# A change to a kernel

A Trainium2 kernel in raw Bass. Each change is traced through the code before it is run; then its result is given, and at the end why.

## The inputs

From the reference program:

~~~python
D_MODEL = 1024
BATCH = 1
SEQ = 256
DEPTH = 2
GRID_W = 64
CTX_LEN = 256
N_MIXERS = 4
HEAD_DIM = 64
ATTN_SCALE = HEAD_DIM ** -0.5
ROPE_THETA = 10000.0
NORM_EPS = 1e-6
Q_BLOCK = 128
N_MOD = 6
DA_HEADS = D_MODEL // (2 * HEAD_DIM)
NA_HEADS = D_MODEL // HEAD_DIM
NA_ROWS_MAX = 8
NA_COLS = 16
LRU_WIDTH = D_MODEL
LRU_BLOCK = 256
LRU_BLOCKS = LRU_WIDTH // LRU_BLOCK
LRU_CONV = 4
LRU_C = 8.0
GQA_Q_HEADS = D_MODEL // HEAD_DIM
GQA_KV_HEADS = GQA_Q_HEADS // 4
D_FF = 4 * D_MODEL
N_FOX = 6
N_DSA = 5
N_SB = 5
N_IDX_HEADS = 8
IDX_DIM = 64
TOPK_MAX = 256
N_MEM = 256
N_CA_HEADS = 4
CA_HEAD_DIM = 128
D_FF_2 = 2816
N_BRANCH = 3
HALF_STEP = 0.5
FGATE_BIAS_OFFSET = 3.0
FOX_W = N_FOX * HEAD_DIM
DSA_W = N_DSA * HEAD_DIM
SB_W = N_SB * HEAD_DIM
CA_W = N_CA_HEADS * CA_HEAD_DIM
IN_SPLITS = (3 * FOX_W, N_FOX, 3 * DSA_W, N_IDX_HEADS * IDX_DIM, IDX_DIM, N_IDX_HEADS, 3 * SB_W, N_BRANCH * D_MODEL)
_drawn_inputs = setup_inputs
def setup_inputs(seed=0):
    out = dict(first_inputs(seed))
    for name, value in second_inputs(seed + 1).items():
        if name != "x":
            out[name + "_2"] = value
    return out
def setup_inputs(seed=0):
    import zlib
    import numpy as np
    out = dict(_drawn_inputs(seed))
    spreads = {}
    factors = {'norm1_g': 6.374,
     'norm2_g': 3.005,
     'a_q_norm_g': 8.0,
     'a_k_norm_g': 8.0,
     'a_lambda_q1': 4.54,
     'a_lambda_k1': 5.833,
     'a_lambda_q2': 4.504,
     'a_lambda_k2': 5.464,
     'a_subln_g': 5.749,
     'b_q_norm_g': 8.0,
     'b_k_norm_g': 8.0,
     'b_rpb': 8.0,
     'ffn1_norm_2': 4.157,
     'mix_norm_2': 2.883,
     'b_fgate_2': 49.704,
     'ca_norm_2': 8.0,
     'mem_norm_2': 8.0,
     'ffn2_norm_2': 5.457,
     'final_norm_2': 7.895}
    for name, (base, spread) in spreads.items():
        noise = np.random.default_rng([zlib.crc32(name.encode()), seed]).standard_normal(out[name].shape)
        drawn = base * np.exp(spread * noise) if base else spread * noise
        out[name] = jnp.asarray(drawn.astype(out[name].dtype))
    for name, factor in factors.items():
        out[name] = (out[name] * factor).astype(out[name].dtype)
    return out
~~~

## The kernel

This version passes the check below. Parts that the changes do not touch are left out, as marked.

~~~python
import math
from contextlib import ExitStack
import numpy as np
import concourse.bass as bass
from concourse import mybir
F32 = mybir.dt.float32
F32R = mybir.dt.float32r
I32 = mybir.dt.int32
ALU = mybir.AluOpType
ACT = mybir.ActivationFunctionType
P = 128
D = 1024
KT = D // P
S = 256
CTX = slice(0, S)
LAT = slice(S, 2 * S)
ALL = slice(0, 2 * S)
DEPTH = 2
HEAD = 64
GRID_W = 64
FF1 = 4 * D
FF2 = 2816
# ... lines 23 to 55 left out
BANKS = 4
# ... lines 57 to 68 left out
def constant_pack():
# ... lines 70 to 111 left out
    half = HEAD // 2
# ... lines 113 to 116 left out
class Pool:
    def __init__(self, banks, full, free):
        self.banks, self.full, self.free = banks, full, free
        self.n, self.emptied, self.where = 0, 0, {}
    def take(self, key):
        assert key not in self.where, key
        t = self.where[key] = self.n
        self.n += 1
        return self.banks[t % BANKS]
    def taken(self):
        return max(0, self.n - BANKS + 1)
    def nth(self, key):
        return self.where[key] + 1
    def bank(self, key):
        t = self.where[key]
        assert t == self.emptied, (key, t, self.emptied)
        self.emptied += 1
        return self.banks[t % BANKS]
class Seen:
    def __init__(self):
        self.count = {}
    def more(self, sem, n=1):
        self.count[sem.name] = self.count.get(sem.name, 0) + n
        return self.count[sem.name]
# ... lines 141 to 147 left out
def head_norm(i, lag):
    h, rest = divmod(i - lag, 4)
    return h if rest == 0 and 0 <= h < DA_HEADS else None
def stick_step(i, lag):
    h, rest = divmod(i - lag, 2)
# ... lines 153 to 172 left out
def program(nc, I, out):
    ctx = ExitStack()
    with ctx:
        start = (nc.sbuf_base + 31) // 32 * 32
        here, where = [start], {}
        ctx.enter_context(nc.sbuf_tensor("arena", [P, ARENA // 4], F32))
        def over(name, shape, at, dt=F32):
            where[name] = at
            return nc.alloc_sbuf_tensor_at(name, shape, dt, offset=at)
        def place(name, shape, dt=F32):
            t = over(name, shape, here[0], dt)
            here[0] += (4 * int(np.prod(shape[1:])) + 31) // 32 * 32
            assert here[0] <= start + ARENA, name
            return t
        sems = {}
        def sem(name):
            sems[name] = ctx.enter_context(nc.semaphore(name))
            return sems[name]
# ... lines 191 to 196 stand in the diff
        HID1h = over("HID1h", [P, 2, CHUNK, 2 * S], where["BIG"], F32R)
# ... lines 198 to 203 stand in the diff
        con = place("con", [P, PACK.shape[1]])
        cols = place("cols", [P, N_ROWS])
        MOD = place("MOD", [P, DEPTH, N_MOD * KT, 2])
        AM = place("AM", [P, 2, KT, 2])
        gq = place("gq", [P, 6])
        lamt = place("lamt", [P, 8])
        bfg = place("bfg", [P, DEPTH, N_FOX])
        RS = place("RS", [P, 2 * S])
        RM = place("RM", [P, S])
        XQ = place("XQ", [P, 2, 2 * S])
        T12 = place("T12", [P, 2, S])
        T1, T2 = T12[:, 0, :], T12[:, 1, :]
        NT = T12[:, :, :].rearrange("p a b -> p (a b)")
        Lb = place("Lb", [P, 4, 512])
        Pb = place("Pb", [P, 6, 512])
        PT = place("PT", [P, 2, 512])
        TMP = place("TMP", [P, 2, 512])
        SQ = place("SQ", [P, 2, 512])
        RQ = place("RQ", [P, 2, 512])
        mx = place("mx", [P, 2, 4])
        nm = place("nm", [P, 2, 2])
        rs = place("rs", [P, 3, 2])
        rr = place("rr", [P, 3, 2])
        score = XQ
# ... lines 228 to 282 left out
        X_AT, MEM_AT = 8, 0
# ... lines 284 to 288 left out
        v_full, v_free = sem("v_full"), sem("v_free")
        A, V = Pool(pa, a_full, a_free), Pool(pv, v_full, v_free)
# ... lines 291 to 294 left out
        t_ready = sem("t_ready")
        hi_ready = sem("hi_ready")
        lo_ready = sem("lo_ready")
# ... lines 298 to 316 left out
        o_sq = sem("o_sq")
        lam_p = sem("lam_p")
        lam_e = sem("lam_e")
        pos_in = sem("pos_in")
        fb_ready = sem("fb_ready")
        ang_ok = sem("ang_ok")
# ... lines 323 to 328 stand in the diff
        z_dif = sem("z_dif")
        silu_ready = sem("silu_ready")
        log_ready = sem("log_ready")
        m_hi = sem("m_hi")
        m_ready = sem("m_ready")
# ... lines 334 to 342 left out
        def block_of(tiles, width, *parts, split=True):
            blocks.append((split, tiles, width, parts))
# ... lines 345 to 375 left out
        def ffn_weights(gu, down):
# ... lines 377 to 379 left out
            half = FF2 // 2
# ... lines 381 to 383 left out
        def head_out(w, heads, last=slice(0, HEAD)):
# ... lines 385 to 464 left out
        for name, key in (("norm1", "norm1_g"), ("norm2", "norm2_g"), ("bmod", "b_mod"), ("ffn1", "ffn1_norm_2"),
                          ("mix", "mix_norm_2"), ("ca", "ca_norm_2"), ("mem", "mem_norm_2"), ("ffn2", "ffn2_norm_2"),
                          ("subln", "a_subln_g")):
            put_rows(name, I[key].rearrange("l (k p) -> (l k) p", p=P))
        put_rows("final", I["final_norm_2"].rearrange("(k p) -> k p", p=P))
        for name, key in (("aq", "a_q_norm_g"), ("ak", "a_k_norm_g"), ("bq", "b_q_norm_g"), ("bk", "b_k_norm_g")):
# ... lines 471 to 479 left out
        def _(pe):
# ... lines 481 to 501 left out
                state["split"] += 1
                pe.wait_ge(w_split, 2 * (p + 1))
                return view(Wh[:, p % SPLIT, :], i), view(Wl[:, p % SPLIT, :], i)
            def used(pool, key, block=None):
                done[state["block"] if block is None else block] = (pool.full, pool.nth(key))
            def passes(o, a, b, first, last):
# ... lines 508 to 513 stand in the diff
                bank = pool.take(key)
                for i, (a, b) in enumerate(pairs):
                    if ready:
                        pe.wait_ge(lo_ready, seen.more(lo_ready))
                    m = passes(o(bank), a, b, i == 0, i == len(pairs) - 1)
                m.then_inc(pool.full, 1)
            def group(pool, key, o, pairs):
                if pool.taken():
                    pe.wait_ge(pool.free, pool.taken())
                bank = pool.take(key)
                for i, (a, b, ready) in enumerate(pairs):
                    if ready is not None:
                        ready()
                    last = i == len(pairs) - 1
                    mm(o(bank), a, b, i == 0, last, pool.full if last else None)
            def ht(cols_):
                return lambda k: (HTh[:, k, cols_], HTl[:, k, cols_])
            def hx(k):
                return quarter(HTh, X_AT + k), quarter(HTl, X_AT + k)
            def quarters(at, rows=lambda k: slice(0, P)):
                return lambda k: (quarter(HTh, at(k))[rows(k), :], quarter(HTl, at(k))[rows(k), :])
            def linear(pool, key, n0, offsets, x, N, ready=False, rows=lambda k: slice(0, P), tile_ready=lo_ready):
                wh, wl = split_slot()
                tiles = wh.shape[1]
                def weight(k, c):
                    return wh[rows(k), k, c:c + P], wl[rows(k), k, c:c + P]
# ... lines 540 to 546 left out
            def side_by_side(keys, N, tiles, weight, x, tile_ready=lo_ready):
                banks = []
                for pool, key in keys:
                    if pool.taken():
                        pe.wait_ge(pool.free, pool.taken())
                    banks.append(pool.take(key))
                for k in range(tiles):
                    pe.wait_ge(tile_ready, seen.more(tile_ready))
                    for j, (pool, key) in enumerate(keys):
                        m = passes(banks[j][:, 0:N], weight(k, j), x(k), k == 0, k == tiles - 1)
                        if k == tiles - 1:
                            m.then_inc(pool.full, 1)
# ... lines 559 to 570 left out
            def norm(key, tcols):
                N = tcols.stop - tcols.start
                group(A, key, lambda b: b[:, 0:N],
                      [(C("ones")[:, 0:P], squares(k)[:, 0:N], lambda: pe.wait_ge(sq_ready, seen.more(sq_ready)))
                       for k in range(KT)])
            def turn_in(key, tok, tiles):
                for k in range(KT):
                    if V.taken():
                        pe.wait_ge(v_free, V.taken())
# ... lines 580 to 582 left out
            def turn_rows(key, rows):
                if V.taken():
                    pe.wait_ge(v_free, V.taken())
                n = rows.shape[0]
                m = nc.tensor.transpose(V.take(key)[:, 0:n], rows, C("ident")[0:n, 0:n])
                m.then_inc(v_full, 1)
            def condition_rows(pool, key):
                w = raw_slot()
                if pool.taken():
                    pe.wait_ge(pool.free, pool.taken())
# ... lines 593 to 599 left out
            def modulation(i):
# ... lines 601 to 612 left out
                if V.taken():
                    pe.wait_ge(v_free, V.taken())
# ... lines 615 to 619 left out
            def next_modulation(n):
                if n < LATER_MOD:
                    condition_rows(A, ("modr", n))
                if n:
                    pe.wait_ge(a_free, A.nth(("modr", n - 1)))
                    if A.taken():
                        pe.wait_ge(a_free, A.taken())
# ... lines 627 to 630 left out
            def attention(tag, kind, todo, scores, values, dv, o_rows, also=lambda i: None):
                for i in range(len(todo) + 3):
                    if i < len(todo):
                        for m in range(2 if kind == "diff" else 1):
                            pairs = scores(*todo[i], m)
                            if V.taken():
                                pe.wait_ge(v_free, V.taken())
                            b = V.take((tag, "S", i, m))
                            for j, (q, k, *where) in enumerate(pairs):
                                last = j == len(pairs) - 1
                                mm(b[:, where[0] if where else slice(0, todo[i][2])], q, k, j == 0, last,
                                   v_full if last else None)
                    if 0 <= i - 2 < len(todo):
# ... lines 644 to 646 left out
                        if A.taken():
                            pe.wait_ge(a_free, A.taken())
# ... lines 649 to 664 left out
            def near_attention(tag):
                for s in range(len(NEAR_STEPS) + 3):
                    if s < len(NEAR_STEPS):
                        pair, t = NEAR_STEPS[s]
                        for m in range(2):
                            if V.taken():
                                pe.wait_ge(v_free, V.taken())
                            mm(V.take((tag, "S", s, m))[:, 0:512], Qn[sub(m), pair, t * P:(t + 1) * P],
                               Ka[sub(m), pair, 0:512], True, True, v_full)
                    if 0 <= s - 2 < len(NEAR_STEPS):
                        for m in range(2):
                            pe.wait_ge(pn_ready, seen.more(pn_ready))
                            if A.taken():
                                pe.wait_ge(a_free, A.taken())
# ... lines 679 to 682 left out
                    if s >= 3:
                        pair, t = NEAR_STEPS[s - 3]
                        pe.wait_ge(a_free, A.nth((tag, "T", s - 3, 1)))
                        if V.taken():
                            pe.wait_ge(v_free, V.taken())
# ... lines 688 to 694 left out
            def first_layer(i):
# ... lines 696 to 701 left out
                for j in range(order + 2):
                    if j < order:
                        if j % 2 == 0:
                            wh, wl = split_slot()
# ... lines 706 to 708 left out
                        def weight(k, f):
                            return wh[:, k, f * P:(f + 1) * P], wl[:, k, f * P:(f + 1) * P]
# ... lines 711 to 752 left out
                else:
# ... lines 754 to 757 left out
                    N, tc = S, LAT
# ... lines 759 to 761 left out
                norm(("n2", i), tc)
                for c in range(FF1 // P // CHUNK + 1):
# ... lines 764 to 766 left out
                    if i == DEPTH - 1 and c == MEMORY_CHUNK + 1:
                        norm(("nm",), CTX)
# ... lines 769 to 771 left out
                    if c:
                        pe.wait_ge(lo_ready, seen.more(lo_ready, CHUNK))
                        hid = (c - 1) % 2
                        for half in range(2):
                            linear(V, ("dn", i, c - 1), 4 * half, (0, P, 2 * P, 3 * P),
                                   lambda k: (HID1h[:, hid, k, 0:N], HID1l[:, hid, k, 0:N]), N)
            def ffn(l, which):
                tag = ("f", l, which)
                for j in range(FF2 // P):
                    wh, wl = split_slot()
# ... lines 782 to 792 stand in the diff
                half = FF2 // P // 2
                for n in range(KT):
                    if V.taken():
                        pe.wait_ge(v_free, V.taken())
                    b = V.take(((tag, "dn"), n))
                    for r in range(2):
                        wh, wl = split_slot()
                        for k in range(half):
# ... lines 801 to 808 stand in the diff
                            done[state["block"]] = (w_used, state["used"])
                        else:
                            m.then_inc(v_full, 1)
                            used(V, ((tag, "dn"), n))
            def section_pairs(tag):
                for j, offsets in enumerate(((0, P), (0, HEAD), (0, P))):
                    linear(A, (tag, "qk"), 2 * j, offsets, hx, S)
# ... lines 816 to 821 left out
            def mixer(l):
                norm(("mix", l), LAT)
                for n in range(3):
                    linear(A, ("fqk", l), 2 * n, (0, P), hx, S, n == 0)
# ... lines 826 to 829 left out
                for n in range(2):
                    linear(A, (("iq", l), "qk"), 2 * n, (0, P), hx, S)
                wh, wl = split_slot()
                group3(A, (("ik", l), 0), lambda b: b[:, 0:S], [((wh[:, k, 0:P], wl[:, k, 0:P]), hx(k)) for k in range(KT)])
# ... lines 834 to 840 left out
                for j, offsets in enumerate(((0, P), (0, HEAD), (0, P))):
                    linear(A, (("sb", l), "qk"), 2 * j, offsets, hx, S)
                    if j == 0:
                        pe.wait_ge(f_ready, seen.more(f_ready))
                        if V.taken():
                            pe.wait_ge(v_free, V.taken())
# ... lines 847 to 860 left out
                def gate(j):
                    if j % 2 == 0:
                        gate_weights[:] = split_slot()
                    wh, wl = gate_weights
# ... lines 865 to 887 left out
                def stick(step_):
                    h = stick_step(step_, 0)
                    if h is not None:
                        if V.taken():
                            pe.wait_ge(v_free, V.taken())
# ... lines 893 to 897 left out
                    if h is not None:
                        pe.wait_ge(z_one, seen.more(z_one))
                        l1 = Z[:, h % 3, :]
                        if V.taken():
                            pe.wait_ge(v_free, V.taken())
# ... lines 903 to 962 left out
            for t in range(2):
                for half in range(2):
                    if A.taken():
                        pe.wait_ge(a_free, A.taken())
# ... lines 967 to 971 left out
        def _(act):
            seen = Seen()
            steps = [0]
            def step(ins):
                steps[0] += 1
                ins.then_inc(act_step, 1)
                act.wait_ge(act_step, steps[0])
            qn_base = [0]
            prepared = [0]
            def prepare():
                p = prepared[0]
                if p == len(splits):
                    return
                prepared[0] += 1
                i = splits[p]
                act.wait_ge(w_ready[i % RING], loaded(i))
                if p >= SPLIT:
                    full, value = done[splits[p - SPLIT]]
                    act.wait_ge(full, value)
                for runs in halves_of(i):
                    for rows, a, b in runs:
                        ins = nc.scalar.activation(Wh[rows, p % SPLIT, a:b], ring[rows, i % RING, a:b], ACT.Copy)
                    ins.then_inc(w_hi, 1)
            def rounded(hi, t):
                act.wait_ge(t_ready, seen.more(t_ready))
                nc.scalar.activation(hi, t, ACT.Copy).then_inc(hi_ready, 1)
            def square(k, tcols, source):
                act.wait_ge(v_free, V.nth(source))
                nc.scalar.activation(squares(k)[:, 0:tcols.stop - tcols.start], XT[:, k, tcols], ACT.Square).then_inc(sq_ready, 1)
# ... lines 1001 to 1016 left out
            def shifted(shift, tcols, layer):
                for k in range(KT):
                    act.wait_ge(t_ready, seen.more(t_ready))
# ... lines 1020 to 1023 left out
            def norm(key, tcols, root, shift=None, mean=XQ[:, 0, :], split=False, layer=0):
                N = tcols.stop - tcols.start
                act.wait_ge(a_full, A.nth(key))
                b = A.bank(key)
                inverse_root(root[:, 0:N], mean[:, 0:N], b[:, 0:N], D)
                if shift is not None:
                    shifted(shift, tcols, layer)
                elif split:
                    for k in range(KT):
                        rounded(quarter(HTh, X_AT + k), TMP[:, k % 2, 0:S])
# ... lines 1034 to 1078 left out
            def first_layer(i):
# ... lines 1080 to 1119 left out
                if i == 0:
                    todo = units("diff")
                    def head_norms(step_):
                        h = head_norm(step_, 7)
                        if h is not None:
                            act.wait_ge(v_free, V.nth((("att", i), "O", 4 * h + 3)))
                            nc.scalar.activation(SQ[:, h % 2, :], Oa[:, h, :], ACT.Square).then_inc(o_sq, 1)
# ... lines 1127 to 1153 left out
                for c in range(FF1 // P // CHUNK + 1):
                    if i == DEPTH - 1 and c == MEMORY_CHUNK + 1:
                        for k in range(KT):
                            square(k, CTX, ("m", k))
                        norm(("nm",), CTX, RM, None, SQ[:, 0, :])
                    if c < FF1 // P // CHUNK:
                        if c >= 2:
                            act.wait_ge(v_full, V.nth((("dn", i, c - 2), KT - 1)))
                        for j in range(CHUNK):
                            copy((("up", i), c * CHUNK + j), XQ[:, j % 2, 0:N], lambda b: b[:, 0:N], 1.0, ACT.Relu)
                            if j % 2:
                                prepare()
                            rounded(HID1h[:, c % 2, j, 0:N], TMP[:, j % 2, 0:N])
                    if c == FF1 // P // CHUNK and i == DEPTH - 1:
                        scaled_block(("dn", i, c - 1))
                    elif c:
                        for half in range(2):
                            if c == FF1 // P // CHUNK:
                                square_block(("dn", i, c - 1), half, 4, ALL)
                            else:
                                prepare()
            def scaled(k):
                rounded(quarter(HTh, X_AT + k), TMP[:, k % 2, 0:S])
            def scaled_block(key):
                log_exp_table()
                for k in range(KT):
                    scaled(k)
                    square(k, LAT, (key, k))
                    if k % 4 == 3:
# ... lines 1183 to 1198 stand in the diff
                        square_block((tag, "dn"), n, 1, LAT)
                    return
                for n in range(KT):
                    prepare()
                    if n:
                        scaled(n - 1)
                        square(n - 1, LAT, ((tag, "dn"), n - 1))
# ... lines 1206 to 1209 left out
                square(KT - 1, LAT, ((tag, "dn"), KT - 1))
            def index(l, n):
                for t, h in index_steps(n):
# ... lines 1213 to 1215 left out
                    b = A.bank(("ix", l, t, h))
                    if i >= 2:
                        act.wait_ge(ix_used, l * 2 * N_IDX + i - 1)
                    nc.scalar.activation(TMP[:, i % 2, 0:nk], b[:, 0:nk], ACT.Relu).then_inc(a_free, 1)
            def pairs_of(key, dst, scale=lambda j: 1.0, func=ACT.Copy):
                for j, x in enumerate(dst):
# ... lines 1222 to 1224 left out
            def section_values(key, dst, cut_, after=lambda n: None):
# ... lines 1226 to 1230 left out
                for t in range(2):
# ... lines 1232 to 1236 left out
                    nc.scalar.activation(dst[:, t, 256:], b[:, cut_:cut_ + n], ACT.Copy).then_inc(a_free, 1)
# ... lines 1238 to 1241 left out
            def mixer(l):
# ... lines 1243 to 1262 left out
                def stick(step_):
# ... lines 1264 to 1271 left out
                    if h is not None:
                        act.wait_ge(v_free, V.nth(("za", l, h)))
                        nc.scalar.activation(TMP[:, h % 2, :], ZL[:, h % 4, :], ACT.Exp).then_inc(z_exp, 1)
# ... lines 1275 to 1299 left out
                for n in range(KT):
                    act.wait_ge(t_ready, seen.more(t_ready))
                    nc.scalar.activation(quarter(HTh, M_AT[n]), TMP[:, n % 2, 0:S], ACT.Copy).then_inc(m_hi, 1)
# ... lines 1303 to 1330 left out
            act.wait_ge(v_full, V.nth("cond"))
            b = V.bank("cond")
            act.wait_ge(c_zero, 1)
            nc.scalar.activation(cT[:, :, 0], b[:, 0:KT], ACT.Silu).then_inc(c_ready, 1)
            act.wait_ge(c_ready, 1)
            nc.scalar.activation(cT[:, :, 1], b[:, KT:2 * KT], ACT.Silu).then_inc(v_free, 1)
# ... lines 1337 to 1351 left out
        def _(dve):
# ... lines 1353 to 1355 left out
            def step(ins):
                steps[0] += 1
                ins.then_inc(dve_step, 1)
                dve.wait_ge(dve_step, steps[0])
            def halves(tcols):
                return [(LAT, 0)] if tcols == LAT else [(CTX, 1), (LAT, 0)]
            def copy_in(key, dst, src, lo=None):
                dve.wait_ge(v_full, V.nth(key))
                b = V.bank(key)
                ins = v.tensor_copy(dst, src(b))
                if lo is not None:
                    step(ins)
                    ins = v.tensor_tensor(lo, src(b), dst.bitcast(F32), ALU.subtract)
                ins.then_inc(v_free, 1)
            prepared = [0]
            def prepare():
                p = prepared[0]
                if p == len(splits):
                    return
                prepared[0] += 1
                i = splits[p]
                for half, runs in enumerate(halves_of(i)):
                    dve.wait_ge(w_hi, 2 * p + half + 1)
                    for rows, a, b in runs:
                        ins = v.tensor_tensor(Wl[rows, p % SPLIT, a:b], ring[rows, i % RING, a:b],
                                              Wh[rows, p % SPLIT, a:b].bitcast(F32), ALU.subtract)
                    ins.then_inc(w_split, 1)
            def rest(hi, lo, t):
                dve.wait_ge(hi_ready, seen.more(hi_ready))
                v.tensor_tensor(lo, t, hi.bitcast(F32), ALU.subtract).then_inc(lo_ready, 1)
                dve.wait_ge(lo_ready, seen.more(lo_ready))
# ... lines 1387 to 1404 left out
            def modulation():
# ... lines 1406 to 1414 left out
                dve.wait_ge(v_full, V.nth(("mod", 0)))
# ... lines 1416 to 1418 left out
                v.tensor_tensor(MOD[:, 0, 0:n, 1], b[:, 1:2 * n:2], col("bmod", 0, n), ALU.add).then_inc(v_free, 1)
# ... lines 1420 to 1433 left out
            def normed(terms, shift):
                for k in range(KT + 1):
                    if k < KT:
                        for half, gain, r in terms:
                            ins = v.scalar_tensor_tensor(TMP[:, k % 2, half], XT[:, k, half], gain(k), r, ALU.mult, ALU.mult)
                        ins.then_inc(t_ready, 1)
                    if k:
                        j = k - 1
                        dve.wait_ge(hi_ready, seen.more(hi_ready))
                        for half, _, _ in terms:
                            t, hi = TMP[:, j % 2, half], HTh[:, j, half].bitcast(F32)
                            ins = v.scalar_tensor_tensor(HTl[:, j, half], t, shift(j, half), hi, ALU.add, ALU.subtract)
                        ins.then_inc(lo_ready, 1)
                        dve.wait_ge(lo_ready, seen.more(lo_ready))
# ... lines 1448 to 1453 left out
            def normed_quarters(tcols, gain, r, at, tiles=range(KT)):
                for k in range(tiles.start, tiles.stop + 1):
                    if k < tiles.stop:
                        v.scalar_tensor_tensor(TMP[:, k % 2, 0:S], XT[:, k, tcols], gain(k), r, ALU.mult, ALU.mult).then_inc(t_ready, 1)
                    if k > tiles.start:
                        rest(quarter(HTh, at + k - 1), quarter(HTl, at + k - 1), TMP[:, (k - 1) % 2, 0:S])
            def norm(key, name, k0):
                root(key, RS, S)
                normed_quarters(LAT, lambda k: col(name, k0 + k), RS[:, 0:S], X_AT)
            def residual_gated(keys, i, gate, tcols, per_block, tiles=range(KT)):
                for k in tiles:
                    dve.wait_ge(v_full, V.nth(keys(k)))
                    b = V.bank(keys(k))
                    for half, w in halves(tcols):
                        at = half.start - tcols.start
                        m = v.scalar_tensor_tensor(XT[:, k, half], b[:, at:at + S], MOD[:, i, gate * KT + k, w:w + 1],
                                                   XT[:, k, half], ALU.mult, ALU.add)
# ... lines 1471 to 1473 left out
            def residual(keys, factor, tiles=range(KT), per_block=0):
                for k in tiles:
                    dve.wait_ge(v_full, V.nth(keys(k)))
                    b = V.bank(keys(k))
                    v.scalar_tensor_tensor(XT[:, k, LAT], b[:, 0:S], factor, XT[:, k, LAT],
# ... lines 1479 to 1484 stand in the diff
            def attention(tag, kind, todo, mask, scale, o_dst, also=lambda i: None):
                maps = 2 if kind == "diff" else 1
                for i in range(len(todo) + 3):
                    if i < len(todo):
                        n = todo[i][2]
                        for m in range(maps):
                            key = (tag, "S", i, m)
                            dve.wait_ge(v_full, V.nth(key))
                            b = V.bank(key)
                            v.tensor_tensor_reduce(Lb[:, i % 2 * 2 + m, 0:n], b[:, 0:n], mask(*todo[i]), -scale, -NEG,
                                                   ALU.add, ALU.min, nm[:, i % 2, m:m + 1]).then_inc(v_free, 1)
                    if 0 <= i - 1 < len(todo):
# ... lines 1497 to 1499 left out
                        step(v.reciprocal(rr[:, u % 3, 0:maps], rs[:, u % 3, 0:maps]))
                        p0 = Pb[:, u % 3 * 2, 0:n]
                        if maps == 1:
                            v.tensor_scalar(p0, p0, rr[:, u % 3, 0:1], None, ALU.mult).then_inc(pn_ready, 1)
                        else:
                            step(v.tensor_tensor(rr[:, u % 3, 1:2], rr[:, u % 3, 1:2], lamt[:, 5:6], ALU.mult))
                            step(v.tensor_scalar(p0, p0, rr[:, u % 3, 0:1], None, ALU.mult))
                            v.scalar_tensor_tensor(p0, Pb[:, u % 3 * 2 + 1, 0:n], rr[:, u % 3, 1:2], p0,
                                                   ALU.mult, ALU.add).then_inc(pn_ready, 1)
# ... lines 1509 to 1515 left out
            def near_attention(tag):
                for s in range(len(NEAR_STEPS) + 3):
                    if s < len(NEAR_STEPS):
# ... lines 1519 to 1521 left out
                        for m in range(2):
                            h = 2 * pair + m
                            key = (tag, "S", s, m)
                            at, first = s % 2 * 2 + m, mx[:, s % 2, m:m + 1]
                            dve.wait_ge(v_full, V.nth(key))
# ... lines 1527 to 1529 left out
                            v.tensor_tensor_reduce(Lb[:, at, LAT], b[:, LAT], bias[h // 4][:, t, h % 4, :], -1.0, first,
                                                   ALU.add, ALU.min, nm[:, s % 2, m:m + 1]).then_inc(v_free, 1)
# ... lines 1532 to 1544 left out
            def rotated(x, m, key, cos, sin):
                step(v.tensor_tensor(T1[0:m, :], x, cos[0:m, :], ALU.mult))
                dve.wait_ge(v_full, V.nth(key))
                b = V.bank(key)
                v.tensor_tensor(T2[0:m, :], b[0:m, 0:S], sin[0:m, :], ALU.mult).then_inc(v_free, 1)
                dve.wait_ge(v_free, V.nth(key))
                v.tensor_tensor(x, T1[0:m, :], T2[0:m, :], ALU.add).then_inc(q_ready, 1)
                dve.wait_ge(q_ready, seen.more(q_ready))
            def first_layer(i):
# ... lines 1554 to 1560 left out
                for j in range(len(tiles) + 1):
                    if j < len(tiles):
# ... lines 1563 to 1570 left out
                        v.scalar_tensor_tensor(x[:, 0:n], x[:, 0:n], g, r, ALU.mult, ALU.mult).then_inc(qn_ready, 1)
# ... lines 1572 to 1576 left out
                if i == 0:
                    todo = units("diff")
                    def head_norms(step_):
                        h = head_norm(step_, 10)
                        if h is not None:
# ... lines 1582 to 1584 left out
                            v.scalar_tensor_tensor(TMP[:, h % 2, :], Oa[:, h, :], gq[:, 4:5], r, ALU.mult, ALU.mult)\
                             .then_inc(t_ready, 1)
# ... lines 1587 to 1604 left out
                for c in range(FF1 // P // CHUNK + 1):
# ... lines 1606 to 1609 left out
                    if c < FF1 // P // CHUNK:
                        for j in range(CHUNK):
                            key = (("up", i), c * CHUNK + j)
                            t = TMP[:, j % 2, 0:N]
                            dve.wait_ge(a_free, A.nth(key))
                            v.tensor_tensor(t, XQ[:, j % 2, 0:N], XQ[:, j % 2, 0:N], ALU.mult).then_inc(t_ready, 1)
                            if j % 2:
                                prepare()
                            rest(HID1h[:, c % 2, j, 0:N], HID1l[:, c % 2, j, 0:N], t)
                    if c == FF1 // P // CHUNK and i == DEPTH - 1:
                        for k in range(KT):
                            residual_gated(lambda k: (("dn", i, c - 1), k), i, 5, tc, KT + 1, [k])
                            follow((("dn", i, c - 1), k), "ffn1", 0, k)
                    elif c:
                        residual_gated(lambda k: (("dn", i, c - 1), k), i, 5, tc, 4)
            def scaled(name, l, k):
                v.tensor_scalar(TMP[:, k % 2, 0:S], XT[:, k, LAT], col(name, l * KT + k), None, ALU.mult).then_inc(t_ready, 1)
            def scaled_rest(k):
                rest(quarter(HTh, X_AT + k), quarter(HTl, X_AT + k), TMP[:, k % 2, 0:S])
            def follow(key, name, l, k):
                dve.wait_ge(v_free, V.nth(key))
                scaled(name, l, k)
                if k:
                    scaled_rest(k - 1)
                if k == KT - 1:
                    scaled_rest(k)
                if k % 4 == 3:
# ... lines 1637 to 1665 stand in the diff
                        if k == KT - 1:
                            scaled_rest(k)
                    prepare()
            def search(t, part, parts):
                n = P * (t + 1)
                w = work[:, 0:n]
                causal = C("ncausal")[:, t * S:t * S + n]
                if part == 0:
                    step(v.tensor_tensor(w, score[:, t, 0:n], causal, ALU.add))
                for _ in range(TOPK // 8 // parts):
                    step(v.max(top8[:, :], w))
                    step(v.match_replace(w, top8[:, :], w, TAKEN))
                if part == parts - 1:
                    step(v.tensor_scalar(w, w, 0.5 * (NEG + TAKEN), NEG, ALU.is_gt, ALU.mult))
                    step(v.tensor_tensor(nkeep[:, t, 0:n], w, causal, ALU.min))
            def merge(l, br, blocks_=range(2)):
                dve.wait_ge(g_ready, 3 * l + br + 1)
                for n in [4 * c + j for c in blocks_ for j in range(4)]:
                    key = (("br", l, br), n)
                    dve.wait_ge(v_full, V.nth(key))
                    b = V.bank(key)
# ... lines 1687 to 1689 left out
                    v.tensor_tensor(dst, b[:, 0:S], G[:, br * KT + n, :], ALU.mult).then_inc(v_free, 1)
# ... lines 1691 to 1693 left out
                    if br == 2:
                        dve.wait_ge(v_free, V.nth(key))
                        v.tensor_tensor(TMP[:, n % 2, 0:S], M[:, n, :], dst, ALU.add).then_inc(t_ready, 1)
                    if n % 4 == 3:
                        prepare()
            def mixer(l):
# ... lines 1700 to 1705 left out
                for t in range(2):
                    dve.wait_ge(a_free, A.nth((("fv", l, 1), t)))
                    ins = v.tensor_tensor(fga[:, t, :], fga[:, t, :], bfg[:, l, :], ALU.add)
# ... lines 1709 to 1715 left out
                for t in range(2):
                    dve.wait_ge(v_full, V.nth((("iw", l), t)))
                    b = V.bank((("iw", l), t))
                    v.tensor_scalar(wix[:, t, :], b[:, 0:N_IDX], float(np.float32(N_IDX ** -0.5)),
                                    float(np.float32(HEAD ** -0.5)), ALU.mult, ALU.mult).then_inc(v_free, 1)
                dve.wait_ge(v_free, V.nth((("iw", l), 1)))
                prepare()
                def index(n):
                    for t, h in index_steps(n):
# ... lines 1725 to 1730 left out
                        else:
                            ins = v.scalar_tensor_tensor(s, x, wix[:, t, h:h + 1], s, ALU.mult, ALU.add)
# ... lines 1733 to 1753 left out
                def stick(step_):
# ... lines 1755 to 1764 left out
                    if h is not None:
                        dve.wait_ge(v_full, V.nth(("za", l, h)))
                        b = V.bank(("za", l, h))
                        v.tensor_tensor(ZL[:, h % 4, :], b[:, 0:512], ZL[:, h % 4, :], ALU.add).then_inc(v_free, 1)
# ... lines 1769 to 1810 left out
            def angles():
# ... lines 1812 to 1818 left out
                step(v.tensor_scalar(T1, T1, -magic, None, ALU.add))
# ... lines 1820 to 1822 left out
                for c in (turn1, turn2, turn3):
                    step(v.scalar_tensor_tensor(T2, T1, -c, T2, ALU.mult, ALU.add))
                lim = 3.1415925
                cos, sin = C("cos"), C("sin")
                step(v.tensor_scalar(cos, T2, pi / 2, None, ALU.add))
                step(v.tensor_scalar(T1, cos, pi, -2 * pi, ALU.is_gt, ALU.mult))
                step(v.tensor_tensor(cos, cos, T1, ALU.add))
                step(v.tensor_scalar(cos, cos, lim, -lim, ALU.min, ALU.max))
# ... lines 1831 to 1836 left out
                mixer(l)
                cross(l)
                ffn(l, 2)
            root(("fin",), RS, S)
            for k in range(KT):
                v.scalar_tensor_tensor(HTf[:, k, LAT], XT[:, k, LAT], col("final", k), RS[:, 0:S],
# ... lines 1843 to 1848 stand in the diff
            nc.gpsimd.memset(cT, 0.0).then_inc(c_zero, 1)
            for tile, p0, n, lo, hi, src in row_loads:
                pool.dma_start(rowt[p0:p0 + n, tile, lo:hi], src).then_inc(rows_in, 16)
            for j, name in enumerate(("a_lambda_q1", "a_lambda_k1", "a_lambda_q2", "a_lambda_k2")):
                pool.dma_start(lamv[:, j, :], spread(I[name], [[1, HEAD]])).then_inc(small_in, 16)
            pool.dma_start(bfg[:, :, :], spread(I["b_fgate_2"], [[N_FOX, DEPTH], [1, N_FOX]])).then_inc(small_in, 16)
            pool.wait_ge(const_in, 16)
            pool.wait_ge(v_free, V.nth((("dn", 0, FF1 // P // CHUNK - 1), KT - 1)))
# ... lines 1857 to 1862 left out
            for s in range(len(NEAR_STEPS)):
                pool.wait_ge(rr_ready, s + 1)
                for m in range(2):
                    p = Pb[:, s % 3 * 2 + m, :]
                    nc.gpsimd.tensor_scalar(p, p, rr[:, s % 3, m:m + 1], None, ALU.mult).then_inc(pn_ready, 1)
                if s in (0, 4):
                    pool.wait_ge(bias_late[s // 4], 16 * 16)
                if s < 8:
                    for n in range(s % 4 * 2, s % 4 * 2 + 2):
                        mask_columns(2 + s // 4, n)
            pool.wait_ge(v_free, V.nth((("att", 1), "O", len(NEAR_STEPS) - 1)))
# ... lines 1874 to 1879 stand in the diff
                        z = Z[:, h % 3, :]
                        pool.wait_ge(z_dif, l * N_SB + h + 1)
                        nc.gpsimd.tensor_tensor(z, z, C("before"), ALU.mult).then_inc(z_one, 1)
                    h = stick_step(step_, 6)
                    if h is not None:
                        w = TMP[:, h % 2, :]
                        pool.wait_ge(z_exp, l * N_SB + h + 1)
                        nc.gpsimd.tensor_tensor(w, w, C("before"), ALU.mult).then_inc(z_att, 1)
                for n in range(KT):
# ... lines 1889 to 1894 stand in the diff
            sp.dma_start(rowc[0:KT, 0, :], I["c"].rearrange("l (k p) -> (l k) p", p=P)).then_inc(cond_in, 16)
            sp.dma_start(rowc[KT:2 * KT, 0, :], I["c_ctx"].rearrange("(k p) -> k p", p=P)).then_inc(cond_in, 16)
            for i, (_, tiles, width, parts) in enumerate(blocks):
                if i >= RING:
                    if blocks[i - RING][0]:
                        sp.wait_ge(w_split, 2 * (splits.index(i - RING) + 1))
# ... lines 1901 to 1930 left out
~~~

## The check

Each version is built for the chip and then run in the instruction-level simulator with its race detector on. The run must end, and the outputs must be finite and agree with the reference within bounds. A version can fail by a data race, a semaphore race, a deadlock, NaN or inf, wrong values, a read of memory that it has not written, or a refusal by the build. The simulator fills memory that was never written with NaN and refuses most reads of bytes that still belong to an earlier tile.

## Change 1, to the kernel above

~~~diff
--- before.py
+++ after.py
@@ -191,6 +191,8 @@
         XT = place("XT", [P, KT, 2 * S])
         HTh = place("HTh", [P, KT, 2 * S], F32R)
         HTl = place("HTl", [P, KT, 2 * S], F32R)
+        HT = over("HT", [P, 2, KT, 2 * S], where["HTh"], F32R)
+        assert where["HTl"] == where["HTh"] + 4 * KT * 2 * S
         HTf = over("HTf", [P, KT, 2 * S], where["HTh"])
         Oa = over("Oa", [P, KT, 2 * S], where["HTl"])
         BIG = place("BIG", [P, 14336])
@@ -198,6 +200,7 @@
         HID1l = over("HID1l", [P, 2, CHUNK, 2 * S], where["BIG"] + 4 * 2 * CHUNK * 2 * S, F32R)
         HID2h = over("HID2h", [P, FF2 // P, S], where["BIG"], F32R)
         HID2l = over("HID2l", [P, FF2 // P, S], where["BIG"] + 4 * FF2 // P * S, F32R)
+        HID2 = over("HID2", [P, 2, FF2 // P, S], where["BIG"], F32R)
         ring = place("ring", [P, RING, SLOT])
         Wh = place("Wh", [P, SPLIT, SLOT], F32R)
         Wl = place("Wl", [P, SPLIT, SLOT], F32R)
@@ -323,6 +326,9 @@
         rope_ok = sem("rope_ok")
         fe_ready = sem("fe_ready")
         f_ready = sem("f_ready")
+        low_ready = sem("low_ready")
+        g_scaled = sem("g_scaled")
+        u_scaled = sem("u_scaled")
         ix_used = sem("ix_used")
         ch_ready = sem("ch_ready")
         g_ready = sem("g_ready")
@@ -508,6 +514,9 @@
                 for j, (x, y) in enumerate(((a[0], b[1]), (a[1], b[0]), (a[0], b[0]))):
                     m = nc.tensor.matmul(o, lhsT=x, rhs=y, start=first and j == 0, stop=last and j == 2)
                 return m
+            def wide_passes(b, w, x, first, last):
+                nc.tensor.matmul(b.rearrange("p (a n) -> p a n", a=2), lhsT=w[0], rhs=x, start=first, stop=last)
+                return nc.tensor.matmul(b[:, 0:S], lhsT=w[1], rhs=x[:, 0, :], start=False, stop=last)
             def group3(pool, key, o, pairs, ready=False):
                 if pool.taken():
                     pe.wait_ge(pool.free, pool.taken())
@@ -782,11 +791,19 @@
                     keys = [(V, (tag, "g", j)), (V, (tag, "u", j))]
                     def weight(k, s):
                         return wh[:, k, s * P:(s + 1) * P], wl[:, k, s * P:(s + 1) * P]
-                    if j == 0:
-                        side_by_side(keys, S, KT, weight, hx)
-                    else:
-                        for s, (pool, key) in enumerate(keys):
-                            group3(pool, key, lambda b: b[:, 0:S], [(weight(k, s), hx(k)) for k in range(KT)])
+                    banks = []
+                    for pool, key in keys:
+                        if pool.taken():
+                            pe.wait_ge(pool.free, pool.taken())
+                        banks.append(pool.take(key))
+                    for k, s in [(k, s) for k in range(KT) for s in range(2)] if j == 0 else \
+                            [(k, s) for s in range(2) for k in range(KT)]:
+                        if j == 0 and s == 0:
+                            pe.wait_ge(lo_ready, seen.more(lo_ready))
+                        x = HT[:, :, (X_AT + k) // 2, (X_AT + k) % 2 * S:(X_AT + k) % 2 * S + S]
+                        m = wide_passes(banks[s], weight(k, s), x, k == 0, k == KT - 1)
+                        if k == KT - 1:
+                            m.then_inc(v_full, 1)
                     used(V, (tag, "u", j))
                     if j == 0:
                         norm((tag, "n"), LAT)
@@ -801,8 +818,7 @@
                             kk = r * half + k
                             if n == 0:
                                 pe.wait_ge(lo_ready, seen.more(lo_ready))
-                            m = passes(b[:, 0:S], (wh[:, k, :], wl[:, k, :]), (HID2h[:, kk, :], HID2l[:, kk, :]),
-                                       kk == 0, kk == 2 * half - 1)
+                            m = wide_passes(b, (wh[:, k, :], wl[:, k, :]), HID2[:, :, kk, :], kk == 0, kk == 2 * half - 1)
                         if r == 0:
                             m.then_inc(w_used, 1)
                             state["used"] += 1
@@ -1183,16 +1199,23 @@
                         prepare()
             def ffn(l, which):
                 tag = ("f", l, which)
-                for j in range(FF2 // P):
-                    if j == 0:
+                tiles = FF2 // P
+                def upper_half(key, t):
+                    act.wait_ge(v_full, V.nth(key))
+                    nc.scalar.activation(t[:, S:2 * S], V.banks[(V.nth(key) - 1) % BANKS][:, S:2 * S], ACT.Copy).then_inc(low_ready, 1)
+                for j in range(tiles + 1):
+                    if j < tiles:
+                        upper_half((tag, "g", j), XQ[:, j % 2, :])
+                    if j:
+                        rounded(HID2h[:, j - 1, :], TMP[:, (j - 1) % 2, 0:S])
+                    if j < tiles:
                         prepare()
-                        norm((tag, "n"), LAT, RS)
-                    act.wait_ge(v_free, V.nth((tag, "g", j)))
-                    g = XQ[:, j % 2, 0:S]
-                    nc.scalar.activation(g, g, ACT.Silu).then_inc(silu_ready, 1)
-                    if j:
-                        prepare()
-                    rounded(HID2h[:, j, :], TMP[:, j % 2, 0:S])
+                        upper_half((tag, "u", j), TMP[:, j % 2, :])
+                        if j == 0:
+                            norm((tag, "n"), LAT, RS)
+                        act.wait_ge(g_scaled, seen.more(g_scaled))
+                        g = XQ[:, j % 2, 0:S]
+                        nc.scalar.activation(g, g, ACT.Silu).then_inc(silu_ready, 1)
                 if which == 1 or l == DEPTH - 1:
                     for n in range(KT):
                         prepare()
@@ -1479,6 +1502,12 @@
                                            ALU.mult, ALU.add).then_inc(v_free, 1)
                     if per_block and (k + 1) % per_block == 0:
                         prepare()
+            def wide_residual(key, factor, k):
+                dve.wait_ge(v_full, V.nth(key))
+                b = V.bank(key)
+                step(v.scalar_tensor_tensor(XT[:, k, LAT], b[:, 0:S], factor, XT[:, k, LAT], ALU.mult, ALU.add))
+                v.scalar_tensor_tensor(XT[:, k, LAT], b[:, S:2 * S], factor, XT[:, k, LAT],
+                                       ALU.mult, ALU.add).then_inc(v_free, 1)
             def zeros(n):
                 z = C("zero")
                 return bass.AP(tensor=z.tensor, offset=z.offset, ap=[list(z.ap[0]), [0, n]])
@@ -1637,29 +1666,30 @@
                     prepare()
             def ffn(l, which):
                 tag = ("f", l, which)
-                for j in range(FF2 // P):
+                tiles = FF2 // P
+                def halves_added(key, t):
+                    dve.wait_ge(v_full, V.nth(key))
+                    b = V.bank(key)
+                    dve.wait_ge(low_ready, seen.more(low_ready))
+                    v.tensor_tensor(t[:, 0:S], b[:, 0:S], t[:, S:2 * S], ALU.add).then_inc(v_free, 1)
+                for j in range(tiles + 1):
                     if j == 0:
                         prepare()
                         root((tag, "n"), RS, S)
-                    dve.wait_ge(v_full, V.nth((tag, "g", j)))
-                    b = V.bank((tag, "g", j))
-                    v.tensor_tensor(XQ[:, j % 2, 0:S], b[:, 0:S], RS[:, 0:S], ALU.mult).then_inc(v_free, 1)
-                    dve.wait_ge(v_full, V.nth((tag, "u", j)))
-                    b = V.bank((tag, "u", j))
-                    t = TMP[:, j % 2, 0:S]
-                    v.tensor_tensor(t, b[:, 0:S], RS[:, 0:S], ALU.mult).then_inc(v_free, 1)
-                    dve.wait_ge(v_free, V.nth((tag, "u", j)))
-                    dve.wait_ge(silu_ready, seen.more(silu_ready))
-                    v.tensor_tensor(t, t, XQ[:, j % 2, 0:S], ALU.mult).then_inc(t_ready, 1)
+                    if j < tiles:
+                        halves_added((tag, "g", j), XQ[:, j % 2, :])
                     if j:
+                        rest(HID2h[:, j - 1, :], HID2l[:, j - 1, :], TMP[:, (j - 1) % 2, 0:S])
+                    if 0 < j < tiles:
                         prepare()
-                    rest(HID2h[:, j, :], HID2l[:, j, :], t)
+                    if j < tiles:
+                        halves_added((tag, "u", j), TMP[:, j % 2, :])
                 early = which == 2 and l < DEPTH - 1
                 for k in range(KT):
                     prepare()
                     if early and k:
                         scaled_rest(k - 1)
-                    residual(lambda k: ((tag, "dn"), k), 0.5, [k])
+                    wide_residual(((tag, "dn"), k), 0.5, k)
                     if early:
                         dve.wait_ge(v_free, V.nth(((tag, "dn"), k)))
                         scaled("ffn1", l + 1, k)
@@ -1843,6 +1873,17 @@
                                        ALU.mult, ALU.mult).then_inc(h_ready, 1)
         @block.gpsimd
         def _(pool):
+            gated = Seen()
+            def products(tag):
+                for j in range(FF2 // P):
+                    g, t, r = XQ[:, j % 2, 0:S], TMP[:, j % 2, 0:S], RS[:, 0:S]
+                    pool.wait_ge(v_free, V.nth((tag, "g", j)))
+                    nc.gpsimd.tensor_tensor(g, g, r, ALU.mult).then_inc(g_scaled, 1)
+                    pool.wait_ge(v_free, V.nth((tag, "u", j)))
+                    nc.gpsimd.tensor_tensor(t, t, r, ALU.mult).then_inc(u_scaled, 1)
+                    pool.wait_ge(u_scaled, gated.more(u_scaled))
+                    pool.wait_ge(silu_ready, gated.more(silu_ready))
+                    nc.gpsimd.tensor_tensor(t, t, g, ALU.mult).then_inc(t_ready, 1)
             def mask_columns(c, n):
                 x = bias[c][:, n // 4, n % 4, :]
                 nc.gpsimd.tensor_tensor(x, x, C("ncol"), ALU.add).then_inc(bias_ok, 1)
@@ -1874,6 +1915,7 @@
             pool.dma_start(posi[:, :], spread(I["positions_2"], [[1, S]])).then_inc(pos_in, 16)
             pool.dma_start(memtok[:, :, :], I["mem_2"][0].rearrange("(t p) d -> p t d", p=P)).then_inc(mem_in, 16)
             for l in range(DEPTH):
+                products(("f", l, 1))
                 for step_ in range(STICK_STEPS):
                     h = stick_step(step_, 3)
                     if h is not None:
@@ -1889,6 +1931,7 @@
                     pool.wait_ge(m_hi, l * KT + n + 1)
                     nc.gpsimd.tensor_tensor(quarter(HTl, M_AT[n]), TMP[:, n % 2, 0:S],
                                             quarter(HTh, M_AT[n]).bitcast(F32), ALU.subtract).then_inc(m_ready, 1)
+                products(("f", l, 2))
         @block.sync
         def _(sp):
             sp.dma_start(con[:, 0:P], I["pack"][:, 0:P]).then_inc(ident_in, 16)
~~~

### Trace

Step 1. Hunks in order.
- HT [P,2,KT,2S] is laid over HTh and HTl, with an offset assert. HID2 [P,2,22,S] is laid over HID2h and HID2l.
- Three new semaphores: low_ready, g_scaled, u_scaled.
- `wide_passes` runs two matmuls over a 512-column bank.
- PE ffn gate/up: both V banks are taken first, then wide passes run. PE down: wide passes.
- ACT ffn: `upper_half` copies, rounding one trip late, silu after g_scaled.
- DVE: `wide_residual`, `halves_added`, late `rest`.
- Pool: `products` for both ffns of each layer, now incrementing t_ready.

Step 2. Aliases. HTh holds 8·512·4 = 16384 bytes, exactly what the assert demands, so HT[:,1] is HTl. For k=0, X_AT+k=8 gives tile 4, column 0; k=7 gives 15, so tile 7, columns 256:512. `quarter` is not printed, but 16 quarters of S over 8 tiles of 2S fit this. For HID2, `4 * FF2 // P * S` = 88·256 = 22528, and one plane of HID2 is 22·256·4 = 22528. The planes coincide, and no space is added.

Step 3. Matmul arithmetic. The first pass writes wh·xh to columns 0:256 and wh·xl to 256:512: 512 fp32, one bank. The second adds wl·xh into 0:256. Do the written bits hold? The Trainium skill's PSUM page says a first matmul clears the bank's bits and sets those of its output columns; all 512 are set by the k=0 first pass, so `start=False` adds. At the last k the first pass already has stop set before the second adds; the same page says last_mm has no effect. The increment rides the second matmul, and matmuls complete in order. The sum of halves has the old three terms. Whether `b.rearrange` suits the bank object depends on a left-out allocation line; its width of 512 is supported by `V.take(...)[:, 0:512]`.

Step 4. PE bank reuse. Let g_j be take B+2j and u_j be B+2j+1. Before u_j the wait is for B+2j-2 frees, which is u_{j-2} released. Could that block g_j circularly? DVE frees u_{j-2} in its trip j-2, which needs only PE's g and u up to j-2, at j-2 = 0 also PE's norm behind u_0, and earlier work. No cycle. At j=0 the loop makes 8 lo_ready waits, as `side_by_side` did; the down pass at n=0 makes 22, matching 22 rests.

Step 5. PSUM sharing. ACT reads columns 256:512 of a bank, and DVE then reads 0:256 of the same bank. `dve.wait_ge(low_ready, ...)` separates them. Both count g0,u0,g1,u1, one each. DVE's v_free comes after low_ready, so PE's overwrite also follows ACT's read.

Step 6. Trip j=0. ACT: copy g0 to XQ[0] upper; prepare; copy u0 to TMP[0] upper; norm, whose mean is XQ[:,0,:] limited to 0:S, disjoint from the saved upper half. DVE: prepare, `root`, then the g0 sum into XQ[0] lower. Does that sum race with ACT's mean? `root` is not printed, but it must follow ACT's result in RS, and `norm` reads RS directly after it, so it must end completed. Pool multiplies after v_free of g0, hence after RS is final. PE's norm needs squares issued before this ffn. The place of `squares` is left out; nothing printed puts it in XQ or TMP.

Step 7. Trip j=1 or 2. ACT copies g1 into XQ[1] upper, then rounds TMP[0] after Pool's t_ready. DVE sums g1, does rest(0), prepares, sums u1. At j=2 DVE writes XQ[0] lower while Pool once read it for product 0: product 0 raised t_ready, ACT rounded, hi_ready rose, and DVE waited in rest(0). Closed by that chain. TMP[0] lower is rewritten by the u2 sum, also after rest(0), which waits its own lo_ready. ACT's write of XQ[0] upper for g2 follows g_scaled of trip 1, which needs v_free of g1 and so the g0 sum. ACT's u2 copy into TMP[0] upper follows t_ready of trip 1, which needs v_free of u1.

Step 8. Last trip. At j=21 all copies, sums and silu run. At j=22 ACT rounds tile 21 and DVE does rest(21), with no prepare. Prepares: ACT 22 (j=0..21), DVE 1+21 = 22, as before.

Step 9. Can moving ACT's first prepare behind g0 deadlock? It now needs ffn block 0 already split on entry. The old code reached g1, needing two blocks, after one prepare inside ffn on both engines, so at least one was ready on entry. At middle j the new code waits for g_j after j in-loop prepares, the old lead. ACT's prepare follows rounded(j-1), and DVE's w_hi wait follows its g_j sum and rest(j-1); ACT rounded(j-1) needs product j-1, whose DVE sums ended in trip j-1. PE's u_j needs no ACT progress beyond trip j-2. No ring of waits forms.

Step 10. t_ready now has two producers. Could a Pool increment meet a wait meant for DVE? ACT consumed every earlier DVE increment, since v_full of g0 depends on the lo_ready of all eight tiles; after the ffn DVE raises it only past rest(21), which follows Pool's last. silu_ready is counted by `gated` from 0; its printed uses are only in ffn. Pool order f(0,1), stick, merge tail, f(0,2), f(1,1) matches the other engines.

Step 11. Pool operands are all SBUF, legal since GpSimd cannot touch PSUM. t·r then t·g has the u_scaled wait between. ACT's silu overwrites g only after g_scaled. A later RS rewrite by ACT follows the final product through t_ready.

Step 12. `wide_residual`: the first add updates XT through `step`, so the second reads completed data; the second frees the bank. Each instruction has one PSUM tensor input. Followers wait v_free, raised by the second add.

Step 13. No fault was found. The riskiest access is DVE's rewrite of XQ[j%2] lower against Pool's product two trips earlier; `rest(HID2h[:, j - 1, :], ...)` closes it through hi_ready. The remaining doubt lies in left-out helpers and the bank's `rearrange`. The forecast is a pass.

Verdict before the run: it passes the check (chance of passing: 80 in 100).

### Result

The version read memory that it had not written, or went out of bounds.

~~~text
RuntimeError: Attempt to read data for sbuf tensor HT_52 (id: 10) accessed memory that's potentially conflicting with
  - HTh_50 (line 181, 
~~~

## Trying a fix

The message refuses a read made through HT_52 (id: 10) because the bytes may belong to HTh_50. Line 181 stands with HTh_50, and the text is cut there. Step 2 proved only that the addresses coincide. ACT's `rounded(quarter(HTh, X_AT + k), ...)` and DVE's `rest` write the tiles through HTh and HTl; PE then reads them through `HT[:, :, ...]`, a separate allocation that nothing ever writes. The line `HT = over("HT", ...)` set this off. HID2 repeats the slip: written as HID2h and HID2l, read as HID2 in the down pass. A repair must make writer and reader share one allocation while keeping both planes in one operand. Taking HTh and HTl, and HID2h and HID2l, as slices at their definitions does this for every use. HTf and Oa still need the recorded offsets.

~~~diff
--- before.py
+++ after.py
@@ -190,8 +190,7 @@
             return sems[name]
         XT = place("XT", [P, KT, 2 * S])
-        HTh = place("HTh", [P, KT, 2 * S], F32R)
-        HTl = place("HTl", [P, KT, 2 * S], F32R)
-        HT = over("HT", [P, 2, KT, 2 * S], where["HTh"], F32R)
-        assert where["HTl"] == where["HTh"] + 4 * KT * 2 * S
+        HT = place("HT", [P, 2, KT, 2 * S], F32R)
+        HTh, HTl = HT[:, 0, :, :], HT[:, 1, :, :]
+        where["HTh"], where["HTl"] = where["HT"], where["HT"] + 4 * KT * 2 * S
         HTf = over("HTf", [P, KT, 2 * S], where["HTh"])
         Oa = over("Oa", [P, KT, 2 * S], where["HTl"])
@@ -199,7 +198,6 @@
         HID1h = over("HID1h", [P, 2, CHUNK, 2 * S], where["BIG"], F32R)
         HID1l = over("HID1l", [P, 2, CHUNK, 2 * S], where["BIG"] + 4 * 2 * CHUNK * 2 * S, F32R)
-        HID2h = over("HID2h", [P, FF2 // P, S], where["BIG"], F32R)
-        HID2l = over("HID2l", [P, FF2 // P, S], where["BIG"] + 4 * FF2 // P * S, F32R)
         HID2 = over("HID2", [P, 2, FF2 // P, S], where["BIG"], F32R)
+        HID2h, HID2l = HID2[:, 0, :, :], HID2[:, 1, :, :]
         ring = place("ring", [P, RING, SLOT])
         Wh = place("Wh", [P, SPLIT, SLOT], F32R)
~~~

Every wide read now goes through the allocation that its writers used, for HT and for HID2. The space is the same: 2 x 16384 bytes become one piece of 32768, and HTf and Oa keep their places. HTh and HTl become sliced views, as T1 and T2 are; the left-out `quarter` likely accepts them. A left-out use needing a whole tensor, or a later fault hidden by this first read, remains possible. A pass is more likely than not. Chance of passing: 72 in 100.

The patched version stopped with an error in the simulator.

~~~text
RuntimeError: I-7394: start=False matmul into pv0 outside an open accumulation group in that PSUM bank (none started, already stopped, or the data belongs to another group): missing start=True?
~~~

### A second try, on top of the first

The run shows the first fault gone: no read through HT is refused, and a second fault that it hid now shows. I-7394 is a `start=False` matmul into pv0 with no open group in the bank. In `wide_passes` both matmuls carry `stop=last`. At the last k the wide one stops the group, and the narrow one, `b[:, 0:S]` with `start=False, stop=last`, then adds into the stopped bank. Step 3 saw this order but called it harmless from the chip's last_mm rule; the simulator's group tracking refuses it. Gate, up and down all use this helper. A repair must put the only stop last and over all 512 columns. The narrow matmul goes first at the last k, while the wide one still starts the group.

~~~diff
--- before.py
+++ after.py
@@ -514,6 +514,14 @@
                 return m
             def wide_passes(b, w, x, first, last):
-                nc.tensor.matmul(b.rearrange("p (a n) -> p a n", a=2), lhsT=w[0], rhs=x, start=first, stop=last)
-                return nc.tensor.matmul(b[:, 0:S], lhsT=w[1], rhs=x[:, 0, :], start=False, stop=last)
+                assert not (first and last)
+                def wide():
+                    return nc.tensor.matmul(b.rearrange("p (a n) -> p a n", a=2), lhsT=w[0], rhs=x, start=first, stop=last)
+                def narrow():
+                    return nc.tensor.matmul(b[:, 0:S], lhsT=w[1], rhs=x[:, 0, :], start=False, stop=False)
+                if last:
+                    narrow()
+                    return wide()
+                wide()
+                return narrow()
             def group3(pool, key, o, pairs, ready=False):
                 if pool.taken():
~~~

The first matmul of each bank now starts all 512 columns and the last one stops all 512, so every `start=False` falls inside an open group. The same products are summed, and the increment still rides the last matmul issued, so counts stay. The assert holds, since the groups have 8 and 22 tiles. Left as risks are the new ACT, DVE and Pool handshakes, which may not have run in full yet, and the tolerance on the outputs. Chance of passing: 77 in 100.

The patched version passed the check.

The run confirms the two patches together; the first alone did not pass, the second alone was not run, and the patched version was not run on a chip. The first quiets the ownership check over unchanged bytes, the second the group check with the same products. Nothing of the change is given up, and no order between engines is added. That the stop "must" cover "all 512 columns" is not shown: the message speaks of "that PSUM bank".

## Why change 1 failed

The check refuses most reads of bytes that still belong to an earlier tile. Before the change, the tiles that these passes use were written and read as `HTh`, `HTl`, `HID2h` and `HID2l`; the change read them through allocations that wrote none of them. The second rule, from the tool's message, is that under this simulator the late `start=False` matmul here needed an open group in that PSUM bank; `passes` stopped only at `j == 2`. For this alias only the checker objects: the Trainium skill's SBUF page gives an operand a start address, steps and counts, no tensor name, and `lo_ready` orders the read.

The trace in hindsight. Step 2 went wrong in what it took its sums to prove. The sums 16384 and 22528 are correct, but equal addresses were treated as enough for a legal read. It never asked under which name the bytes were written, though the check says that bytes still belonging to an earlier tile are refused.

The printed code showed it: `HT` and `HID2` occur in their `over` lines and as operands that PE reads, nowhere as a destination. The older overlays were no precedent for a cross-name read: `HTf` is written by name in `v.scalar_tensor_tensor(HTf[:, k, LAT], ...`, and `HID1h` is both rounded and read as `HID1h`.

Step 3 went wrong as a forecast of the check. It noticed that the first pass at the last k has stop set before the second adds, and settled this by the chip's rule that last_mm has no effect. The second run showed that the simulator counts a stopped group as closed. The patched version, with the wide matmul last at the last k, was accepted.

Step 13 then ranked the `XQ` rewrite as the riskiest access and left out both the aliases and the order of the stop. The semaphore chains of steps 4 to 10 do not bear on either refusal.

To carry over. When a change adds an overlaid tensor in order to read existing data in a new shape, find a write under that same name before the read, after which the bytes no longer belong to another tile; for most reads matching addresses and ordered semaphores are not enough under this simulator, whereas views of one allocation were accepted here. When one accumulation in a PSUM bank is split into matmuls of different widths over the same partitions, let no `start=False` matmul of it follow one that carries the stop, even where the chip ignores it: the simulator's group tracking refused that here.
